# A change to a kernel

A Trainium2 kernel in Tile. Each change is traced through the code before it is run; then its result is given, and at the end why.

## The inputs

From the reference program:

~~~python
D_MODEL = 1024
BATCH = 1
SEQ = 1024
DEPTH = 2
DEC_BATCH = 8
DEC_SEQ = 4
PAST_LEN = 8192
PAGE_SIZE = 128
N_A_LAYERS = DEPTH // 2
N_B_LAYERS = DEPTH - N_A_LAYERS
GROUP_SIZE = 16
N_GROUPS = D_MODEL // GROUP_SIZE
STATE_N = 64
HEAD_DIM = 64
N_HEADS = D_MODEL // HEAD_DIM
N_KV_HEADS = 4
Q_PER_KV = N_HEADS // N_KV_HEADS
WINDOW = 128
D_FF = 4 * D_MODEL
EPS = 1e-6
DT_MIN = 1e-3
DT_MAX = 1e-1
F32 = jnp.float32
kernel_name = "yoco_s5_swa_sink_decoder_step"
_drawn_inputs = setup_inputs
def setup_inputs(seed: int = 0) -> dict:
    key = jax.random.key(seed)
    ks = jax.random.split(key, 32)
    def nrm(k, shape, scale):
        return jax.random.normal(k, shape, F32) * scale
    n_idx = jnp.arange(STATE_N, dtype=F32)
    a_shape = (N_A_LAYERS, N_GROUPS, STATE_N)
    return {
        "x_prompt": nrm(ks[0], (BATCH, SEQ, D_MODEL), 1.0),
        "x_sample": nrm(ks[1], (DEC_BATCH, DEC_SEQ, D_MODEL), 1.0),
        "state_ssm_re": nrm(ks[2], (N_A_LAYERS, DEC_BATCH, N_GROUPS, STATE_N), 0.5),
        "state_ssm_im": nrm(ks[3], (N_A_LAYERS, DEC_BATCH, N_GROUPS, STATE_N), 0.5),
        "cache_k": nrm(ks[4], (DEC_BATCH, WINDOW, N_KV_HEADS, HEAD_DIM), 1.0),
        "cache_v": nrm(ks[5], (DEC_BATCH, WINDOW, N_KV_HEADS, HEAD_DIM), 1.0),
        "norm_mix": 1.0 + nrm(ks[6], (DEPTH, D_MODEL), 0.02),
        "norm_ffn": 1.0 + nrm(ks[7], (DEPTH, D_MODEL), 0.02),
        "ssm_a_re": -0.5 + nrm(ks[8], a_shape, 0.01),
        "ssm_a_im": math.pi * n_idx + nrm(ks[9], a_shape, 0.01),
        "ssm_log_dt": jax.random.uniform(ks[10], (N_A_LAYERS, N_GROUPS), F32,
                                         minval=math.log(DT_MIN), maxval=math.log(DT_MAX)),
        "ssm_b_re": nrm(ks[11], (N_A_LAYERS, N_GROUPS, STATE_N, GROUP_SIZE), (2 * GROUP_SIZE) ** -0.5),
        "ssm_b_im": nrm(ks[12], (N_A_LAYERS, N_GROUPS, STATE_N, GROUP_SIZE), (2 * GROUP_SIZE) ** -0.5),
        "ssm_c_re": nrm(ks[13], (N_A_LAYERS, N_GROUPS, GROUP_SIZE, STATE_N), (2 * STATE_N) ** -0.5),
        "ssm_c_im": nrm(ks[14], (N_A_LAYERS, N_GROUPS, GROUP_SIZE, STATE_N), (2 * STATE_N) ** -0.5),
        "ssm_d": nrm(ks[15], (N_A_LAYERS, D_MODEL), 0.5),
        "ssm_w_glu": nrm(ks[16], (N_A_LAYERS, D_MODEL, 2 * D_MODEL), D_MODEL ** -0.5),
        "kv_norm": 1.0 + nrm(ks[17], (D_MODEL,), 0.02),
        "w_kv": nrm(ks[18], (D_MODEL, 2 * N_KV_HEADS * HEAD_DIM), D_MODEL ** -0.5),
        "k_norm": 1.0 + nrm(ks[19], (HEAD_DIM,), 0.02),
        "w_q": nrm(ks[20], (N_B_LAYERS, D_MODEL, N_HEADS * HEAD_DIM), D_MODEL ** -0.5),
        "q_norm": 1.0 + nrm(ks[21], (N_B_LAYERS, HEAD_DIM), 0.02),
        "attn_sinks": nrm(ks[22], (N_B_LAYERS, N_HEADS), 0.5),
        "w_o": nrm(ks[23], (N_B_LAYERS, N_HEADS * HEAD_DIM, D_MODEL), (N_HEADS * HEAD_DIM) ** -0.5),
        "w_up": nrm(ks[24], (DEPTH, D_MODEL, D_FF), D_MODEL ** -0.5),
        "w_down": nrm(ks[25], (DEPTH, D_FF, D_MODEL), D_FF ** -0.5),
    }
def setup_inputs(seed=0):
    import zlib
    import numpy as np
    out = dict(_drawn_inputs(seed))
    spreads = {}
    factors = {'ssm_a_re': 14.255, 'kv_norm': 2.865, 'k_norm': 2.827, 'q_norm': 8.0, 'attn_sinks': 8.0}
    for name, (base, spread) in spreads.items():
        noise = np.random.default_rng([zlib.crc32(name.encode()), seed]).standard_normal(out[name].shape)
        drawn = base * np.exp(spread * noise) if base else spread * noise
        out[name] = __import__('jax').numpy.asarray(drawn.astype(out[name].dtype))
    for name, factor in factors.items():
        out[name] = (out[name] * factor).astype(out[name].dtype)
    return out
~~~

## The kernel

This version passes the check below. Parts that the changes do not touch are left out, as marked.

~~~python
import math
from contextlib import ExitStack
import numpy as np
from concourse import mybir
import concourse.bass as bass
F=mybir.dt.float32; R=mybir.dt.float32r; I32=mybir.dt.int32
AF=mybir.ActivationFunctionType; OP=mybir.AluOpType
P=128; D=1024; NT=1056; NB=352; NH=528; KT=8; DFF=4096; EPS=1e-6
G=64; LC=8; NCH=128
SLOT=2176
TOK=[128*j for j in range(8)]+[NT-P]
NEG=-1e30
SLOPES=[float(2.0**(-8.0*(h+1)/16)) for h in range(16)]
def host_consts():
# ... lines 15 to 39 left out
    return dict(cst=c,nd=nd,ns=ns,sel=sel)
class Core:
    def __init__(self, ctx, tc, I, consts):
# ... lines 43 to 56 left out
        self.sink=self.sm(16); self.nsink=self.sm(16); self.sinkS=self.sm(4); self.nsinkS=self.sm(4)
# ... lines 58 to 75 left out
    auxtag="aux"
    def bank(self, tag=None):
        tag=tag or self.auxtag
        return self.pp[tag].tile([P,512],F,name="b_"+tag,tag="b_"+tag)
    def slot(self, i, dt=F, shape=(P,SLOT)):
# ... lines 81 to 91 left out
    def load(self, i, ap, kt, m):
        t=self.wt(i,F,(P,kt,m))
        self.nc.sync.dma_start(t,ap)
        return t
    def split(self, i, raw, gam=None, eng=None):
        nc=self.nc; kt,m=raw.shape[1],raw.shape[2]
        hi=self.wt(3+i,R,(P,kt,m)); lo=self.wt(6+i,R,(P,kt,m))
        if gam is None:
# ... lines 100 to 107 left out
    def prep(self, jobs):
        raws={}; ws={}; wid={}; lru=[0,1,2]
        at={}
        for i,j in enumerate(jobs):
            if j.get('w') is None: continue
            c=j.get('wid',lru[0]); lru.remove(c); lru.append(c); wid[i]=c
            at.setdefault(i-j.get('la',3),[]).append((0,i))
            at.setdefault(i-j.get('sa',2),[]).append((1,i))
        def loads(k):
            for o,i in at.get(k,[]):
                if o==0: raws[i]=self.load(wid[i],*jobs[i]['w'])
        def splits(k):
            for o,i in at.get(k,[]):
                if o==1: ws[i]=self.split(wid[i],raws.pop(i),jobs[i].get('gam'),jobs[i].get('eng'))
        return jobs,ws,loads,splits
    def run(self, st):
        jobs,ws,loads,splits=st
        prev=None
        for i,j in enumerate(jobs):
            loads(i)
            if 'pre' in j: j['pre']()
            if prev is not None: prev()
# ... lines 130 to 132 left out
        if prev is not None: prev()
# ... lines 134 to 136 left out
    def mm_tile(self, ps, hi, lo, c0, X, start=True, stop=True, mid=None, kts=None, K=None):
        nc=self.nc; K=K or len(X)
        for k in (kts if kts is not None else range(K)):
            if self.late and k: self.late.pop(0)()
            if len(self.late)>4: self.late.pop(0)()
            if mid is not None: mid(k)
            x=X[k]
            for part,w in ((0,hi),(1,hi),(0,lo)):
                wk=w[:,k,c0:c0+P]
                for nb in range(3):
                    nc.tensor.matmul(ps[nb][:,:NB],wk,x[:,part,nb*NB:(nb+1)*NB],
                        start=start and k==0 and part==0 and w is hi, stop=stop and k==K-1 and w is lo)
    def mm_last(self, ps, hi, lo, c0, X):
        for nb in range(3):
            for k,x in enumerate(X):
                if self.late and k: self.late.pop(0)()
                for part,w in ((0,hi),(1,hi),(0,lo)):
                    self.nc.tensor.matmul(ps[nb][:,:NB],w[:,k,c0:c0+P],x[:,part,nb*NB:(nb+1)*NB],start=k==0 and part==0 and w is hi,stop=k==len(X)-1 and w is lo)
# ... lines 155 to 161 left out
    def xpart(self, x, t, gam, p, eng=None):
        nc=self.nc
        if gam is None:
# ... lines 165 to 169 left out
    def xsq(self, x, first, tmp=None):
        nc=self.nc; tmp=self.sqx if tmp is None else tmp
        if first: nc.scalar.square(self.acc,x)
        else:
            nc.scalar.square(tmp,x)
            nc.vector.tensor_tensor(self.acc,self.acc,tmp,op=OP.add)
    def rms_tok(self):
        nc=self.nc
        ps=self.bank()
        for j in range(9):
            nc.tensor.matmul(ps[:,j:j+1],self.acc[:,TOK[j]:TOK[j]+P],self.ones,start=True,stop=True)
        return self.rstd(ps)
# ... lines 182 to 194 left out
    def s_ops(self, gam, xd, B):
# ... lines 196 to 198 left out
        sc={}
# ... lines 200 to 202 left out
        def hi(j,n,dst,src,g=None):
            op[j][n]=dst
            if g is None: A.copy(dst[:,0],src)
            else: A.mul(dst[:,0],src,g)
            def low():
                if g is None: V.tensor_tensor(dst[:,1],src,dst[:,0].bitcast(F),op=sub)
                else: V.scalar_tensor_tensor(dst[:,1],src,g,dst[:,0].bitcast(F),op0=mult,op1=sub)
            return low
        ga=lambda j: gam[:,2*j:2*j+1]; gb=lambda j: gam[:,2*j+1:2*j+2]
        stt=V.scalar_tensor_tensor
        def diff(j): V.tensor_tensor(sc[j][0],up(2*j),lo(2*j),op=sub)
        def gx(j): A.mul(sc[j][1],up(2*j+1),gb(j))
        def s2(j): stt(sc[j][2],sc[j][0],ga(j),sc[j][1],op0=mult,op1=sub)
        def s4(j): stt(sc[j][0],lo(2*j+1),gb(j),sc[j][2],op0=mult,op1=add)
        def s3(j): stt(sc[j][2],up(2*j),ga(j),sc[j][1],op0=mult,op1=sub)
        def own(j):
            l=[hi(j,'3',xt(2*j+1),sc[j][1]),hi(j,'4',xt(2*j),sc[j][0])]
            for f in l: f()
        def full(j,t12,b,t3):
            diff(j); l5=hi(j,'5',t12[1],sc[j][0],ga(j)); gx(j); l1=hi(j,'1',b[0],lo(2*j),ga(j))
            s2(j); l5(); l6=hi(j,'6',t12[0],sc[j][2]); l2=hi(j,'2',b[1],lo(2*j+1),gb(j))
            l1(); s4(j); l6(); l2(); s3(j); l7=hi(j,'7',t3,sc[j][2]); own(j); l7()
        def ready(m):
            self.xsq(self.x[m],m==0)
            nc.sync.dma_start(xd[m],self.x[m])
            if m==1:
                Z.e=self.g.tile([P,592],F,name="exb",tag="exb")[:,0:NH]
                for j in range(4): sc[j]=[self.ex[:,0:NH],self.ex[:,NH:2*NH],Z.e]
                Z.h=two(12); full(0,two(10),two(B[0]),Z.h[0])
            if m==3: full(1,two(11),two(B[1]),Z.h[1])
        def free(k):
            if k==0:
                t=two(8); diff(2); l5=hi(2,'5',t[1],sc[2][0],ga(2)); gx(2); s2(2); l5(); l6=hi(2,'6',t[0],Z.e); s4(2); l6(); s3(2)
            if k==1:
                t=two(B[2]); l=[hi(2,'1',t[0],lo(4),ga(2)),hi(2,'2',t[1],lo(5),gb(2))]
                for f in l: f()
                own(2)
            if k==2: Z.b=two(B[3]); hi(3,'1',Z.b[0],lo(6),ga(3))()
            if k==3: Z.h=two(1); hi(2,'7',Z.h[0],Z.e)()
            if k==4: Z.t=two(3); diff(3); hi(3,'5',Z.t[1],sc[3][0],ga(3))()
        def late(n):
            if n==0: l2=hi(3,'2',Z.b[1],lo(7),gb(3)); gx(3); s2(3); l6=hi(3,'6',Z.t[0],Z.e); l2(); s4(3); l6()
            if n==1: s3(3); own(3); hi(3,'7',Z.h[1],Z.e)()
        def part(m,a,b,p):
            if (m,'b') not in sc:
                if m//2 not in sc: sc[m//2]=two(B[m//2])
                sc[m,'b']=op[m//2]['12'[m%2]]=sc[m//2][m%2]
            self.xpart(self.x[m][:,a:b],sc[m,'b'][:,:,a:b],gam[:,m:m+1],p)
        def begin(E):
            Z.e=self.g.tile([P,592],F,name="exb",tag="exb")[:,0:NH]
            Z.t=[two(i) for i in (7,9,10,11)]; Z.h=two(12)+two(8)
            w=self.wt(1); a,b=E
            for j,l in enumerate(((self.acc[:,0:NH],self.acc[:,NH:NT],w[:,0:NH]),(self.ex[:,0:NH],self.ex[:,NH:2*NH],Z.e),
                (a[:,0:NH],a[:,NH:NT],b[:,0:NH]),(b[:,NH:NT],b[:,1088:1088+NH],b[:,1088+NH:1088+NT]))): sc[j]=list(l)
            Z.todo=[]; Z.l={}; Z.sq=self.sm(18)
        def ready2(m):
            self.nc.sync.dma_start(xd[m],self.x[m])
            part(m,512,NH,0)
            j=m//2
# ... lines 262 to 275 stand in the diff
            if n<4: s4(n); s3(n); Z.l[n]=[hi(n,'4',Z.o(2*n),sc[n][0]),hi(n,'7',Z.h[n],sc[n][2]),hi(n,'3',Z.o(2*n+1),sc[n][1])]
            else:
                for j in range(4): Z.l[j][n-4]()
        def scale(): V.tensor_tensor(self.rtok,Z.sq[:,0:9],Z.sq[:,9:18],op=add); self.rstd(self.rtok)
        Z.scale=scale; Z.o=xt; Z.part=part; Z.begin=begin; Z.ready=ready2; Z.square=square; Z.late=late2
        return op,ready,free,late,Z
    def mlp_s(self, w_up, w_down, sops, xd, final, EV, OD, TAG, WID, R3, att=False):
        nc=self.nc; V=nc.vector; A=nc.scalar; T=nc.tensor; jobs=[]; Z=lambda:None
        op,ready,free,late=sops[:4]
        hd=self.dp.tile([32,P,NT],F,name="hd")
        wv=w_up.rearrange("(j a k) m -> a k j m",a=2,k=P)
        raw={}; sets={}; S={}
        def load(p):
            ts=[self.wt(0,F,(P,4,256)),self.wt(2,F,(P,4,256))] if p%2==0 else [self.wt(1,F,(P,4,256)),Z.E[0].rearrange("p (j m) -> p j m",j=4)]
            for a in range(2): nc.sync.dma_start(ts[a],wv[a][:,:,256*p:256*p+256])
            raw[p]=ts
        ORD0='1256473'; ORD='1265743'
        def prep(p,n,later=False):
            r1,r2=raw[p]; i=(ORD if p else ORD0).index(n)
            w=self.wt(TAG[i],R,(P,2,4,P)) if i!=2 else Z.w6
            a11,a21,a12,a22=r1[:,:,0:P],r1[:,:,P:256],r2[:,:,0:P],r2[:,:,P:256]
            if n in '56' and (p,1) not in S:
                S[p,1]=Z.s[0]; V.tensor_tensor(Z.s[0],a21,a22,op=OP.add)
            if n=='1': src=a11
            if n=='2': src=a12
            if n=='4': src=a22
            if n=='5': src=Z.s[0]
            if n=='6': src=Z.s[1]; V.tensor_tensor(src,a11,Z.s[0],op=OP.subtract)
            if n=='7': src=Z.s[2]; V.tensor_tensor(src,a21,a11,op=OP.subtract)
            if n=='3': src=Z.s[3]; V.tensor_tensor(src,a12,Z.s[1],op=OP.add)
            A.copy(w[:,0],src)
            sets[p,n]=w
            low=lambda: V.tensor_tensor(w[:,1],src,w[:,0].bitcast(F),op=OP.subtract)
            if later: return low
            low()
        def prod(p,n,js,bank,start,stop,mid=None):
            w=sets[p,n]
            for j in js:
                if mid: mid(j)
                o=op[j][n]
                for part,q in ((0,0),(1,0),(0,1)):
                    for h in range(2):
                        T.matmul(bank[:,h,0:264],w[:,q,j,:],o[:,part,264*h:264*h+264],start=start and j==js[0] and part==0 and q==0,stop=stop and j==js[-1] and q==1,skip_group_check=True)
        v2=lambda ap: ap.rearrange("p (h n) -> p h n",h=2)
        ns=[0,0]
        def tot(a,bank):
            s=self.tqa[:,NH*(ns[0]%2):NH*(ns[0]%2)+NH]; ns[0]+=1
            V.tensor_tensor(v2(s),v2(a),bank[:,:,0:264],op=OP.add); return s
        def emit(s,p,i,h):
            V.scalar_tensor_tensor(s,s,0.0,self.rbc[:,NH*h:NH*h+NH],op0=OP.max,op1=OP.mult)
            q=Z.st[ns[1]%4]; ns[1]+=1
            A.square(q,s); nc.sync.dma_start(hd[2*p+i][:,NH*h:NH*h+NH],q)
        c1,u2,u3=self.sqx[:,0:NH],self.sqx[:,NH:NT],self.ex[:,0:NH]
        def room(k):
            if k==5: t=self.slot(R3[0]); Z.E=[t[:,0:1024],t[:,1088:2112]]; Z.f=[t]
            if k==6: Z.w6=self.slot(R3[1],R)[:,0:1024].rearrange("p (a j m) -> p a j m",a=2,j=4)
            if k==7:
                t=self.slot(R3[2]); Z.E+=[t[:,0:1024]]; Z.f+=[t]
                if att: sops[4].begin(Z.f)
                Z.st=[t[:,1088+NH*i:1088+NH*i+NH] for i in range(2)]+[self.ex[:,NH:2*NH],sops[4].e]
            if k in (5,7): Z.s=[e[:,512*i:512*i+512].rearrange("p (j m) -> p j m",j=4) for e in Z.E[1:3] for i in range(2)]
            if k==6 and not att: prep(0,'5')
        def pair(p):
            b={}
            def q(n): b[n]=self.pp["q"].tile([P,2,512],F,name="b_q",tag="b_q"); return b[n]
            def slot(n):
                def mm(_):
# ... lines 343 to 349 stand in the diff
                        prod(p,'2',range(4),q('2'),True,True)
# ... lines 351 to 357 stand in the diff
                    if n=='5': prod(p,'5',range(4),q('5'),True,True,(lambda j: self.rms_tok() if j==0 else None) if p==0 and not att else None)
                    if n=='4a': prod(p,'4',(0,1),q('4'),True,True)
                    if n=='4b':
                        prod(p,'4',(2,3),b['4'],False,True)
                        def f():
                            emit(b['s'],p,0,0); emit(b['s2'],p,1,1); emit(tot(u3,b['4']),p,1,0)
                        return f
                    if n=='4':
                        prod(p,'4',range(4),q('4'),True,True)
                        return lambda: emit(tot(u3,b['4']),p,1,0)
                    if n=='6':
                        prod(p,'6',range(4),b['A'],False,True)
                        return lambda: A.copy(v2(u2),b['A'][:,:,0:264])
                    if n=='7':
                        prod(p,'7',range(4),b['A'],False,True,(lambda j: self.bcast_tok(self.rtok,self.rbc) if j==2 else None) if p==0 else None)
                        def f():
                            A.copy(v2(u3),b['A'][:,:,0:264])
                            b['s2']=tot(u3,b['5'])
                            if p: emit(b['s2'],p,1,1)
                        return f
                    if n=='3':
                        prod(p,'3',range(4),b['5'],False,True)
                        return lambda: emit(tot(u2,b['5']),p,0,1)
                return mm
            if p==0 and att:
                Y=sops[4]; l2=Y.late
                def m0():
                    self.psum(aux=2,q=2,A=1)
                    while Y.todo: Y.todo.pop(0)()
                    l=[prep(0,n,True) for n in '56']
                    for f in l: f()
                def m2(): l2(2); l2(3); f=prep(0,'4',True); l2(4); f()
                def m3():
                    l2(5); f=prep(0,'7',True); Y.scale(); f()
                def m4(): f=prep(0,'3',True); l2(6); f(); load(1)
                mids=[m0,lambda: (l2(0),l2(1)),m2,m3,m4,lambda: None,lambda: prep(1,'1'),lambda: prep(1,'2')]
                return [dict(mm=slot(n),mid=f) for n,f in zip(('1','2b','5','6','4a','7','4b','3'),mids)]
            if p==0:
                mids=[lambda: (self.psum(aux=2,q=2,A=1),late(0),load(1)),lambda: prep(0,'6'),None,lambda: prep(0,'4'),lambda: late(1),
                    lambda: prep(0,'7'),lambda: prep(0,'3'),lambda: prep(1,'1'),lambda: prep(1,'2')]
                return [dict(mm=slot(n),**({'mid':f} if f else {})) for n,f in zip(('1','2a','5','2b','6','4a','7','4b','3'),mids)]
            def mid(i):
                def f():
                    if i==1 and p<15: load(p+1)
                    if i==2 and p==15: hload(0)
                    if i>4 and p==15: hsplit(0,2*i-10); hsplit(0,2*i-9)
                    if i<5: prep(p,ORD[i+2])
                    elif p<15: prep(p+1,ORD[i-5])
                return f
            return [dict(mm=slot(n),mid=mid(i)) for i,n in enumerate(ORD)]
        hs={}
        def hload(e):
            hs[e]=[self.hl(i) for i in (OD if e%2 else EV)]
            for k in range(4): nc.sync.dma_start(hs[e][k][:,1,:].bitcast(F),hd[4*e+k])
        def xload(m):
            self.x[m]=self.g.tile([P,NT],F,name=f"x{m}",tag=f"x{m}"); nc.sync.dma_start(self.x[m],xd[m])
        def hsplit(e,k):
            t=hs[e][k]; r=t[:,1,:].bitcast(F)
            A.copy(t[:,0,:],r); V.tensor_tensor(t[:,1,:],r,t[:,0,:].bitcast(F),op=OP.subtract)
        def down(e,mp):
            def mm(w):
                pss=[self.acc_tile(),self.acc_tile()]
                if e==0 and mp==0: pss.reverse()
                def ev(j):
                    m=2*mp+j
                    for nb in range(3):
                        xn=self.nb(self.x[m],nb)
                        V.tensor_tensor(xn,xn,pss[j][nb][:,:NB],op=OP.add)
                    if e==7: final(m)
                self.mm_tile(pss[0],w[0],w[1],0,hs[e])
                ev(0)
                (self.mm_last if e==7 and mp==3 else self.mm_tile)(pss[1],w[0],w[1],P,hs[e])
                return lambda: ev(1)
            def mid():
                if e==0 and mp==0:
                    self.psum(aux=2,acc=6)
                    for m in range(8): xload(m)
                if mp==(e==0) and e<7: hload(e+1)
                if mp>1 and e<7: hsplit(e+1,2*mp-4); hsplit(e+1,2*mp-3)
            d=dict(w=(w_down[e*512:(e+1)*512,mp*256:(mp+1)*256].rearrange("(k p) m -> p k m",p=P),4,256),mm=mm,mid=mid)
            if e==0 and mp<3: d['la'],d['sa']=((7,3),(7,1),(3,1))[mp]; d['wid']=WID[mp]
            return d
# ... lines 440 to 446 stand in the diff
        S=self.Ss=[self.slot(i) for i in range(13)]; W=[self.wt(i) for i in range(9)]; X=self.x; ident=self.ident
        mult,add,sub=OP.mult,OP.add,OP.subtract
        x_t=[s[:,0:2048].rearrange("p (r d) -> p r d",r=2) for s in S[9:13]]
        def pc(t,a,n): return t[:,a:a+n]
        v3=lambda ap,g: ap.rearrange("p (g n) -> p g n",g=g)
        E_=[pc(S[i],0,1024).rearrange("p (c g k) -> p c g k",c=2,g=4) for i in (0,1)]
        U_=[v3(pc(S[i],1024,1152),8) for i in (0,1)]
        PT_=[v3(pc(S[i],0,1024),8) for i in (2,3)]
        Q_=[pc(S[i],1024,1152).rearrange("p (c g t e) -> p c g t e",c=2,g=4,t=9) for i in (2,3)]
        T_=[[W[0][:,0:848],W[6][:,0:848]],[S[i][:,0:848] for i in (4,5)]]
        H_=pc(S[4],1024,1096).rearrange("p (c g k) -> p c g k",c=2,g=4)
        dt0=pc(S[5],1024,576); dt1=pc(S[5],1600,576)
        zy=v3(pc(S[6],1088,1088),8)
        zs=v3(pc(S[7],1024,512),4)
        Kd=[pc(S[7],1536+240*i,240) for i in (0,1)]
        pt0=pc(S[8],0,512); pt1=pc(S[8],512,512)
        P_=pc(S[8],1024,1024).rearrange("p (c g t e) -> p c g t e",c=2,g=4,t=8)
        xsb=[v3(W[4],8),v3(W[7],8)]; zt=v3(W[5],8); uf=W[8].rearrange("p (g r c) -> p g r c",g=8,r=8)
        xst=[v3(X[3][:,0:1024],8),v3(X[4][:,0:1024],8)]
        Bd=[W[2][:,256*i:256*i+256].rearrange("p (c g e) -> p c g e",c=2,g=4) for i in (0,1)]
        rt=self.rt; ac=self.accs
        Bg=pc(rt,0,1024).rearrange("p (c g e) -> p c g e",c=2,g=32)
        Cq=pc(rt,1024,1024).rearrange("p (c g e) -> p c g e",c=2,g=32)
        B16=pc(ac,0,1024).rearrange("p (c g e) -> p c g e",c=2,g=32)
        A8=pc(ac,1024,512).rearrange("p (c g e) -> p c g e",c=2,g=32)
        h0=pc(ac,1536,512).rearrange("p (c b g) -> p c b g",c=2,b=8)
        ex=self.ex
        ap9=pc(ex,0,576).rearrange("p (c g t) -> p c g t",c=2,g=32)
        Shi=pc(ex,576,512).rearrange("p (c b g) -> p c b g",c=2,b=8)
        Hf=pc(ex,1088,64).rearrange("p (c g) -> p c g",c=2)
        rho8=pc(ex,1152,32); rp=pc(ex,1184,8); Dg=pc(ex,1192,8); ssq=pc(ex,1200,9)
        dma=nc.sync.dma_start
        W0=W[0]
        dma(W0[0:32,256:258],I['ssm_log_dt'].rearrange("o (a b) -> (o a) b",b=2))
        dma(W0[0:32,0:128],I['ssm_a_re'].rearrange("o (a b) n -> (o a) (b n)",b=2))
        dma(W0[0:32,128:256],I['ssm_a_im'].rearrange("o (a b) n -> (o a) (b n)",b=2))
        nat=[S[k][0:32,0:2048] for k in range(4)]
        for c,nm in ((0,'ssm_b_re'),(1,'ssm_b_im')):
            dma(nat[c],I[nm].rearrange("o (a b) n c -> (o a) (b n c)",b=2))
        g2=W[1][0:2,0:512]
        dma(g2.rearrange("b (a c) -> b a c",c=16),I['norm_mix'][0:1,:].rearrange("o (a b c) -> (o b) a c",b=2,c=16))
        xs=S[4][32:64,0:1024]
        dma(xs,I['x_sample'].rearrange("b t d -> (b t) d"))
        xp=I['x_prompt'][0].rearrange("(k j) d -> k j d",j=8)
        for t in xst: PL.memset(t,0.0)
        def scatter(ft):
            for h in range(2):
                p0=32*(ft%4)+8*h
                dma(xst[ft//4][p0:p0+8,4-4*h:8-4*h,:],I['x_sample'][:,::-1,ft*128:ft*128+128])
        for j in range(4): dma(x_t[j],xp[:,2*j:2*j+2,:]); scatter(j)
        for c,nm in ((0,'ssm_c_re'),(1,'ssm_c_im')):
# ... lines 498 to 527 left out
        pb=self.bank()
# ... lines 529 to 532 left out
        are=pc(pr,0,32); aim=pc(pr,32,32); ldt=pc(pr,64,32); dt=pc(pr,96,32)
# ... lines 534 to 582 left out
        A.activation(pc(W[6],256,256),ra,AF.Sin,scale=-1.0,bias=self.halfpi)
# ... lines 584 to 606 left out
        pt=[pt0,pt1]
        for lo,j in ((2,2),(4,3),(8,4)): grow(PL,B16,lo,lo,sd(j),pt)
        grow(PL,A8,2,2,sd(6),pt)
        f=pc(pr,512,64).rearrange("p (c g) -> p c g",c=2)
        V.tensor_scalar(nr,ab[0],-1.0,None,op0=add)
        V.tensor_tensor(w3,ab[1],aim,op=mult)
        V.tensor_tensor(w2,nr,are,op=mult)
        V.tensor_tensor(w4,ab[1],are,op=mult)
        V.tensor_tensor(nr,nr,aim,op=mult)
        V.tensor_tensor(w2,w2,w3,op=add)
        V.tensor_tensor(w4,w4,nr,op=sub)
# ... lines 618 to 628 left out
        grow(PL,A8,4,4,sd(7),pt)
# ... lines 630 to 637 left out
        pb=self.bank()
# ... lines 639 to 641 left out
        def prelude2():
# ... lines 643 to 647 left out
            A.copy(self.sink,pk[:,0:16]); A.mul(self.nsink,pk[:,0:16],-1.0)
# ... lines 649 to 666 left out
        def s1_p(ft,eng=PL,t=None):
            gs=gsl(ft); t=[a[:,0:448].rearrange("p (g t e) -> p g t e",g=4,t=7) for a in t or pt]
# ... lines 669 to 683 left out
        def s1_e(ft,eng=PL,t=None):
            gs=gsl(ft); t=[a[:,0:448].rearrange("p (g t e) -> p g t e",g=4,t=7) for a in t or pt]
# ... lines 686 to 814 left out
        self.psum(aux=3,s=2,c=1)
# ... lines 816 to 832 left out
        self.psum(aux=5,acc=3); self.new_rt()
# ... lines 834 to 863 left out
    def glu(self, w, final, tail, rest, states, last):
# ... lines 865 to 887 left out
        def job(i):
            m=i//2; gate=i%2==0
            def mm(wt):
# ... lines 891 to 898 left out
                if i==15:
                    wg=last['w']
                    for k in range(9):
# ... lines 902 to 904 left out
                        if k:
                            self.mm_tile(ps,wt[0],wt[1],0,self.zs,kts=(k-1,),K=8)
                            last['free'](k-1)
# ... lines 908 to 919 left out
            d=dict(w=(w[:,c0:c0+P].rearrange("(k p) m -> p k m",p=P),8,P),mm=mm)
            if i==0: d.update(pre=pre,wid=1,eng=nc.gpsimd)
            if i==1: d['mid']=lambda: self.psum(aux=2,acc=6)
            if i==13: d['pre']=lambda: last['load']()
            if i==15: d['mid']=lambda: last['prep']()
            return d
        return [job(i) for i in range(16)]
    def kvq(self, X, qs, vs, out):
# ... lines 928 to 934 left out
        def norm(dst,g,sq):
# ... lines 936 to 956 left out
            return [lambda: A.square(sq(),dst()),ms,spread]+[lambda i=i: bc(i) for i in range(3)]
        nrm=[]
        sc={}
        def norm_row(dst,g):
            if not sc:
                t=self.slot(qs[3],R)
                sc['hi']=t[:,0:NT]; sc['lo']=t[:,NT:2*NT]; sc['b']=self.g.tile([P,592],R,name="exb",tag="exb")[:,0:P]
                A.copy(sc['b'].rearrange("p (h n) -> p h n",h=2),self.bones.unsqueeze(2).to_broadcast([P,2,64]))
            e=self.ex
            rs=[e[:,64:416],e[:,768:1120]]; us=[e[:,416:768],self.tq[3],self.tq[2]]
            def lo(i):
                V.tensor_tensor(self.nb(sc['lo'],i),self.tq[i],self.nb(sc['hi'],i).bitcast(F),op=OP.subtract)
            def sq():
                for i in range(3):
                    d=self.nb(dst(),i)
                    A.square(self.nb(sc['hi'],i),d); PL.tensor_tensor(self.tq[i],d,d,op=OP.mult)
                for i in range(3): lo(i)
            pbs=[None]*3
            def a(i):
                pb=pbs[i]=self.bank()[:,:NB]; r=rs[i%2]; u=us[i]
                T.matmul(pb,sc['b'],self.nb(sc['hi'],i),start=True,stop=False)
                T.matmul(pb,sc['b'],self.nb(sc['lo'],i),start=False,stop=True)
                A.activation(r,pb,AF.Ln,scale=1.0/64,bias=self.epsc)
                A.activation(r,r,AF.Exp,scale=-0.5)
                A.square(u,r)
# ... lines 982 to 995 left out
        def tile(dst,g,w,gam,kt=None,old=False,last=False):
            def mm(wt):
                ps=self.acc_tile()
                def mid(k):
                    if kt==1:
                        if k==1: self.rms_tok()
# ... lines 1002 to 1005 left out
                def evac_n():
                    rest=nrm[:] if kt is None else []
# ... lines 1008 to 1019 left out
            return dict(w=(w.rearrange("(k p) m -> p k m",p=P),8,P),mm=mm,gam=gam)
        vps=[]
        def vjob(h):
# ... lines 1023 to 1047 left out
            return dict(w=(I['w_kv'][512*h:512*h+512,256:512].rearrange("(k p) m -> p k m",p=P),4,256),mm=mm,gam=gkv[:,4*h:4*h+4])
        def q(m):
            if self.q[m] is None:
                t=self.slot(qs[m//2])
                self.q[m]=t[:,0:NT]; self.q[m+1]=t[:,NT:2*NT]
            return self.q[m]
        jobs=[tile(lambda t=t: self.kf[t],self.gqk[:,1:2],I['w_kv'][:,128*t:128*t+128],gkv,kt=t) for t in range(2)]
        jobs+=[vjob(0),vjob(1)]
        nv=len(jobs)+1
        jobs+=[tile(lambda m=m: q(m),self.gqk[:,0:1],I['w_q'][0][:,128*m:128*m+128],gq,old=m>5,last=m==7) for m in range(8)]
        jobs[nv]['sa']=1
        return jobs
    def attn(self, X, out, final, Y):
        nc=self.nc; I=self.I; V=nc.vector; A=nc.scalar; T=nc.tensor; PL=nc.gpsimd
        mult,add,sub=OP.mult,OP.add,OP.subtract
        ident=self.ident; dma=nc.sync.dma_start
        Z=lambda:None
        CH=((0,2),(2,4),(4,6),(6,8))
        def setup():
            f32=lambda ap: ap.bitcast(F)
            Z.ex=self.g.tile([P,592],F,name="exb",tag="exb"); Z.nd=Z.ex[:,0:256]
            Z.K=[self.slot(X[0],R,(P,2,1024)),None]
            Z.Q=[self.slot(X[1],R,(P,4,512)),None]
            t=self.slot(X[3])
            self.sq7=t[:,64:64+NT]
            Z.os=t[:,0:64].rearrange("p (k n) -> p k n",k=2)
            Z.bias=t[:,1152:2176].rearrange("p (h n) -> p h n",h=4)
            t=self.slot(X[4])
            Z.S=[t[:,1040*i:1040*i+1040].rearrange("p (h n) -> p h n",h=4) for i in range(2)]
        def setup2():
            Z.Q[1]=self.slot(X[5],R,(P,4,512)); Z.K[1]=self.slot(X[6],R,(P,2,1024))
            Z.PT=self.slot(X[7])[:,0:2048].rearrange("p (a k n) -> p a k n",a=2,k=2)
            t=self.wt(2)
            Z.Kn=t[:,0:512].rearrange("p (b d) -> p b d",b=8); Z.Vc=t[:,512:1024].rearrange("p (b d) -> p b d",b=8)
            t=self.wt(5)
            Z.Qm=t[:,0:256].rearrange("p (b n) -> p b n",b=8); Z.PTs=t[:,256:512]; Z.ok=t[:,512:1024]
            t=self.wt(8)
            Z.PTn=t[96:128,0:256]; Z.xt=t[:,512:512+288]
            Z.Kc=self.ex[:,0:1024].rearrange("p (b n) -> p b n",b=8)
            Z.ns=self.ex[:,1024:1216]
            Z.Ss=Z.ex[:,256:578].rearrange("p (f n) -> p f n",f=2)
            Z.oh=None
        st=[[self.sm(4) for _ in range(4)] for _ in range(2)]
        sst=self.sm(8)
        def krow(v): return slice(64*(v%2),64*(v%2)+64)
        def build_k(v,p,eng=PL):
            kf=self.kf[v//2][:,0:1024]; a=krow(v); b=krow(v+p); k=Z.K[v%2]
            A.copy(k[b,0,:],kf[a])
            eng.tensor_tensor(k[b,1,:],kf[a],k[a,0,:].bitcast(F),op=sub)
        def build_q(v,hf,i,eng=PL):
            d=Z.Q[hf]; q=self.q[2*v+i][:,512*hf:512*hf+512]
            A.copy(d[0:64,2*i],q[0:64]); A.copy(d[64:128,2*i+1],q[64:128])
            eng.tensor_tensor(d[64:128,2*i],q[0:64],d[0:64,2*i].bitcast(F),op=sub)
            eng.tensor_tensor(d[0:64,2*i+1],q[64:128],d[64:128,2*i+1].bitcast(F),op=sub)
        def build_bias(v):
            for h in range(4): A.mul(Z.bias[:,h,:],Z.nd,SLOPES[4*v+h])
# ... lines 1104 to 1110 stand in the diff
                o=bs[h//2][:,(h%2)*256+k0:(h%2)*256+256]
                for p in range(2):
                    T.matmul(o,q[:,h,qc],Z.K[v%2][:,p,kc],start=p==0,stop=p==1)
            for h in range(4):
                V.tensor_tensor_reduce(S[:,h,k0:256],bs[h//2][:,(h%2)*256+k0:(h%2)*256+256],Z.bias[:,h,k0:256],1.0,-3e38,OP.add,OP.max,mx[:,h:h+1])
            V.scalar_tensor_tensor(nm,mx,-1.0,self.nsink[:,4*v:4*v+4],op0=mult,op1=OP.min)
            live[s]=(S,k0,den,rd,nm)
        def soft(s):
            S,k0,den,rd,nm=live[s]
            for h in range(4):
                A.activation(S[:,h,k0:257],S[:,h,k0:257],AF.Exp,bias=nm[:,h:h+1],accum_out=den[:,h:h+1])
        def norm(s):
            S,k0,den,rd,nm=live[s]
            for h in range(4):
                if h%2==0: V.reciprocal(rd[:,h:h+2],den[:,h:h+2])
                V.tensor_scalar(S[:,h,k0:256],S[:,h,k0:256],rd[:,h:h+1],None,op0=mult)
        def trans(s):
            S,k0,*_=live.pop(s)
            for kb in range(k0//128,2):
                pb=self.bank("pt")
                for h in range(4):
                    T.transpose(pb[:,128*h:128*h+128],S[:,h,128*kb:128*kb+128],ident)
                live[s,kb]=pb
        def copy_p(s):
            if s%8: A.copy(Z.PT[:,s%2,0,:],live.pop((s,0)))
            V.tensor_copy(Z.PT[:,s%2,1,:],live.pop((s,1)))
        def pv(s):
            v,b=divmod(s,8)
            pb=live[s,'o']=self.bank("pv")
            ks=range(0 if b else 1,2)
            for kb in ks:
                for r in range(2):
                    T.matmul(pb[64*r:64*r+64,0:256],self.v[:,b-1+kb,64*v:64*v+64],Z.PT[:,s%2,kb].rearrange("p (k r n) -> p r k n",k=2,r=2)[:,r],
                        start=kb==ks[0],stop=kb==1)
        def split_o(s):
            v,b=divmod(s,8)
            if Z.oh is None: Z.oh=self.g.tile([P,2,2,2,288],R,name="oh",tag="rt")
            n0=128*(b%2); o=Z.oh[:,(b//2)%2]; pb=live.pop((s,'o'))[:,0:256].rearrange("p (k n) -> p k n",k=2)
            A.copy(o[:,0,:,n0:n0+128],pb)
            V.tensor_tensor(o[:,1,:,n0:n0+128],pb,o[:,0,:,n0:n0+128].bitcast(F),op=sub)
            if b==7:
                A.copy(o[:,0,:,256:288],Z.os)
                PL.tensor_tensor(o[:,1,:,256:288],Z.os,o[:,0,:,256:288].bitcast(F),op=sub)
        wts={}
        def oproj(v,c,m):
            n=256 if c<3 else 288
            pb=self.bank("acc"); o=Z.oh[:,c%2,:,:,:n]
            hi,lo=wts[v,m//4]; c0=(m%4)*P
            for k in range(2):
                for part,wt in ((0,hi),(1,hi),(0,lo)):
                    T.matmul(pb[:,:n],wt[:,k,c0:c0+P],o[:,part,k,:],start=k==0 and part==0 and wt is hi,stop=k==1 and wt is lo)
# ... lines 1162 to 1172 left out
        def s_k(v,h):
            r=krow(v)
            if True:
                pb=self.bank("pt")
# ... lines 1177 to 1248 left out
        def w_load(v):
            for h in range(2):
                raws[h]=self.load(h,I['w_o'][0][256*v:256*v+256,512*h:512*h+512].rearrange("(k p) m -> p k m",p=P),2,512)
# ... lines 1252 to 1265 left out
            if b==1 and v: wts[v,0]=self.split(0,raws[0],eng=PL)
            if b%2: outs(1)
            trans(s)
            adds()
            copy_p(s)
            if s>28:
                for m in range(4): final(4*((s+1)%2)+m,256*((s-29)//2),256*((s-29)//2)+256,1)
            i=b if v else b-1
            if i==5: s_norm(v)
            if s+1<32: soft(s+1)
            if s==0: wts[0,0]=self.split(0,raws[0],eng=PL)
            outs(2)
            pv(s)
            adds()
            if s+1<32: norm(s+1)
            outs(2-b%2)
            if s>27:
                for m in range(4): final(4*(s%2)+m,256*((s-28)//2),256*((s-28)//2)+256,0)
            if i==6:
                s_pv(v)
                if v<3: s_load(v+1)
            chunk(s)
            if b in (0,1): build_q(v,1,b)
            if b==2: wts[v,1]=self.split(1,raws[1],eng=PL)
            if v<3:
                if b in (2,3): build_k(v+1,b-2)
                if b in (4,5): build_q(v+1,0,b-4)
                if b==6: build_bias(v+1)
            if s>1 and self.pend: self.pend.pop(0)()
            if s==1: outk(); dma(Z.ns,self.C['ns'])
            if s in (8,16):
                c,nm=(('k_s','cache_k'),('v_s','cache_v'))[s//8-1]
                dma(out[c][:,0:124].rearrange("b p h d -> b (p h d)"),I[nm][:,4:128].rearrange("b p h d -> b (p h d)"))
            if i in (0,1): s_k(v,i)
            if i==2: s_score(v)
            if i==4: s_soft(v)
            if i==5: s_trans(v)
            if b==4 and v<3: w_load(v+1)
            if s==31: adds()
        def ajob(i):
            def mm(w):
                if i==0:
                    self.psum(sc=2,pt=2,pv=1,acc=3); self.auxtag="acc"
                    start()
                for s in range(4*i,4*i+4): step(s)
                return None
            return dict(mm=mm)
        def tail(w):
            n=len(todo)-8
            for i in range(n): outs(1,True); adds()
            for m in range(4): final(4+m,256,512,1)
            for k in (5,6,7): Y.f['room'](k)
# ... lines 1318 to 1325 stand in the diff
    def y_out(self, slots, y_p, y_s):
        nc=self.nc; self.late=[]; n=[0]; bufs=[]
        yp=y_p[0].rearrange("(b p) d -> p b d",p=P); ys=y_s.rearrange("b q d -> q b d")
        def part(m,i):
            c=slice(m*P,m*P+P)
            def go():
                if not bufs: bufs.extend(self.slot(k) for k in slots)
                pb=self.bank(); o=bufs[n[0]%len(bufs)]; n[0]+=1
                if i<2:
                    for j in range(4):
                        nc.tensor.transpose(pb[:,j*P:j*P+P],self.x[m][:,(4*i+j)*P:(4*i+j+1)*P],self.ident)
                    nc.scalar.copy(o[:,0:512],pb)
                    nc.sync.dma_start(yp[:,4*i:4*i+4,c],o[:,0:512].rearrange("p (b n) -> p b n",b=4))
                else:
                    nc.tensor.transpose(pb[0:32,0:P],self.x[m][:,1024:1056],self.ident)
                    nc.scalar.copy(o[0:32,0:P],pb[0:32,0:P])
                    for q in range(4): nc.sync.dma_start(ys[3-q][:,c],o[8*q:8*q+8,0:P])
            return go
        def final(m):
            self.late.extend(part(m,i) for i in range(3))
        return final
def yoco_kernel(tc, I, C, out):
    with ExitStack() as ctx:
        c=Core(ctx,tc,I,C)
        g=c.gcol; st=[]
        XS=[7,9,10,11,12,8,0,2]; H=[1,3,5,4,6]
        xd=c.dp.tile([8,P,NT],F,name="xd")
        B=(7,9,0,2); OD=(1,3,5,4)
        so=c.s_ops(g[:,16:24],xd,B); last={}
        jobs=c.glu(I['ssm_w_glu'][0],so[1],None,lambda: st[1][0](),lambda: st[1][1](),last)
        X1=[None]*8
        def x1(m):
            X1[m]=c.xsplit(c.x[m],XS[m]); c.xsq(c.x[m],m==0)
        up,f=c.mlp_s(I['w_up'][0],I['w_down'][0],so,xd,x1,B,OD,(3,6,None,5,8,4,7),(0,2,1),(5,4,6)); jobs+=up; last.update(f)
        jobs+=c.kvq(X1,H[:4],H[4],out)
        xd1=c.dp.tile([8,P,NT],F,name="xd1")
        so1=c.s_ops(g[:,40:48],xd1,OD)
        up,so1[4].f=c.mlp_s(I['w_up'][1],I['w_down'][1],so1,xd1,c.y_out((8,10,11,12),out['y_p'],out['y_s']),OD,B,(5,8,None,3,6,4,7),(2,0,1),(0,2,6),True)
        jobs+=c.attn(XS,out,so1[4].part,so1[4])
        st.append(c.prep(jobs+up))
        def early():
            _,ws,loads,splits=st[0]
            f=[]
            def first(n):
                if not f: f.append(c.glu_first(lambda: ws[0]))
                f[0](n)
            return first,loads,splits
        st.append(c.ssm([out['re_p'],out['im_p']],[out['re_s'],out['im_s']],early))
        c.run(st[0])
        while c.late: c.late.pop(0)()
_INS=['x_prompt','x_sample','state_ssm_re','state_ssm_im','cache_k','cache_v','norm_mix','norm_ffn','ssm_a_re','ssm_a_im','ssm_log_dt',
      'ssm_b_re','ssm_b_im','ssm_c_re','ssm_c_im','ssm_d','ssm_w_glu','kv_norm','w_kv','k_norm','w_q','q_norm','attn_sinks','w_o','w_up','w_down']
_OUTS=[('y_p',(1,1024,1024)),('y_s',(8,4,1024)),('re_p',(1,1,64,64)),('im_p',(1,1,64,64)),('k_p',(1,128,4,64)),('v_p',(1,128,4,64)),
       ('re_s',(1,8,64,64)),('im_s',(1,8,64,64)),('k_s',(8,128,4,64)),('v_s',(8,128,4,64))]
def kernel(**inputs):
# ... lines 1381 to 1384 left out
    arrays,I,C,out={},{},{},{}
    for name in _INS:
        a=np.ascontiguousarray(inputs[name])
        arrays[f"in_{name}_dram"]=a
        I[name]=nc.dram_tensor(f"in_{name}_dram",a.shape,mybir.dt.from_np(a.dtype),kind="ExternalInput").ap()
# ... lines 1390 to 1398 left out
~~~

## The check

Each version is built for the chip and then run in the instruction-level simulator with its race detector on. The run must end, and the outputs must be finite and agree with the reference within bounds. A version can fail by a data race, a semaphore race, a deadlock, NaN or inf, wrong values, a read of memory that it has not written, or a refusal by the build. The simulator fills memory that was never written with NaN and refuses most reads of bytes that still belong to an earlier tile. Tile gives a tile its slot at its first write; tiles of one tag take their slots in the order in which the code first writes them, while other ready work may be reordered; a deadlock over slots is found when the kernel is built.

## Change 1, to the kernel above

~~~diff
--- before.py
+++ after.py
@@ -262,14 +262,14 @@
             if m%2: gx(j); diff(j); l5=hi(j,'5',Z.t[j][1],sc[j][0],ga(j))
             part(m,512,NH,1)
             for _ in range(2-m%2): Z.todo and Z.todo.pop(0)()
-            for i in {4:(0,1),5:(2,3,4),6:(5,6),7:(7,8)}.get(m,()): square(i)
+            for i in {4:(0,),5:(1,2),6:(3,),7:(4,5)}.get(m,()): square(i)
             if m%2:
                 l=[]
                 def a(): s2(j); l.append(hi(j,'6',Z.t[j][0],sc[j][2]))
                 Z.todo+=[a,l5,lambda: l[0]()]
         def square(i):
             f,j=divmod(i,9)
-            pb=self.bank(("pt","sc")[i%2] if f==0 else "aux")
+            pb=self.bank(("pt","sc")[i%2] if i<6 else "aux")
             for k in range(4): nc.tensor.transpose(pb[:,P*k:P*k+P],self.x[4*f+k][:,TOK[j]:TOK[j]+P],self.ident)
             A.activation(pb,pb,AF.Square,accum_out=Z.sq[:,i:i+1])
         def late2(n):
@@ -343,7 +343,7 @@
                     if n=='1':
                         b['A']=self.pp["A"].tile([P,2,512],F,name="b_A",tag="b_A")
                         def m1(j):
-                            for i in range(3 if j else 0): sops[4].square(6+3*j+i)
+                            for i in ((6,),(7,8),(9,),(10,))[j]: sops[4].square(i)
                         prod(p,'1',range(4),b['A'],True,True,m1 if p==0 and att else None)
                         return lambda: A.copy(v2(c1),b['A'][:,:,0:264])
                     if n=='2':
@@ -351,7 +351,7 @@
                         return lambda: emit(tot(c1,b['2']),p,0,0)
                     if n=='2a': prod(p,'2',range(3),q('2'),True,True)
                     if n=='2b':
-                        if att: prod(p,'2',range(4),q('2'),True,True,lambda j: None)
+                        if att: prod(p,'2',range(4),q('2'),True,True,lambda j: [sops[4].square(i) for i in (11+2*j,12+2*j)[:2-j//3]])
                         else: prod(p,'2',(3,),b['2'],False,True)
                         def f(): b['s']=tot(c1,b['2'])
                         return f
@@ -440,7 +440,7 @@
         for p in range(16): jobs+=pair(p)
         for e in range(8):
             for mp in range(4): jobs.append(down(e,mp))
-        return jobs,dict(load=lambda: load(0),prep=lambda i=None: [prep(0,n) for n in ('12' if i is None else '12'[i])],free=lambda k: (free(k),room(k)),room=room)
+        return jobs,dict(load=lambda: load(0),prep=lambda i=None: [prep(0,n,i is not None) for n in ('12' if i is None else '12'[i])],free=lambda k: (free(k),room(k)),room=room)
     def ssm(self, out_p, out_s, early):
         nc=self.nc; I=self.I; V=nc.vector; A=nc.scalar; PL=nc.gpsimd; T=nc.tensor
         self.psum(aux=8)
@@ -1104,7 +1104,7 @@
         live={}
         def scores(s,tag="sc"):
             v,b=divmod(s,8); k0=0 if b else 128; S=Z.S[s%2]; mx,nm,den,rd=st[s%2]
-            V.tensor_copy(S[:,:,256],self.sink[:,4*v:4*v+4])
+            A.copy(S[:,:,256],self.sink[:,4*v:4*v+4])
             bs=[self.bank(tag) for _ in range(2)]
             q=Z.Q[b//4]; qc=slice(128*(b%4),128*(b%4)+128); kc=slice(128*(b-1)+k0,128*b+128)
             for h in range(4):
@@ -1318,8 +1318,9 @@
             Y.f['load']()
             for m in range(9):
                 if m<8: outs(1,True); adds()
+                if m in (4,5): low()
                 if m<8: Y.ready(m)
-                if m in (3,4): Y.f['prep'](m-3)
+                if m in (3,4): low=Y.f['prep'](m-3)[0]
             self.auxtag="aux"; self.new_rt()
             return None
         return [ajob(i) for i in range(8)]+[dict(mm=tail)]
~~~

### Trace

1. The hunks, in order.
(a) `ready2`: tail squares become m=4:(0,), 5:(1,2), 6:(3,), 7:(4,5).
(b) `square`: the bank tag is "pt"/"sc" for i<6, otherwise "aux".
(c) Slot '1', p=0, att: `m1` runs squares (6,), (7,8), (9,), (10,).
(d) Slot '2b', att: the mid runs `(11+2*j,12+2*j)[:2-j//3]`.
(e) `prep` entry: passes `i is not None` as `later`, so the low half is returned.
(f) `scores`: the copy of sinks into `S[:,:,256]` moves from VectorE to ScalarE.
(g) `tail`: `low()` runs at m=4 and 5, and is taken from `prep(...)[0]` at m=3 and 4.

2. Is every column of `Z.sq` (18 wide) written exactly once? The tail gives 0; 1,2; 3; 4,5. Slot '1' gives j=0: 6; j=1: 7,8; j=2: 9; j=3: 10. Slot '2b' gives j=0: 11,12; j=1: 13,14; j=2: 15,16; and at j=3 `2-3//3`=1, so 17 alone. That is 0..17 with none repeated. `divmod(17,9)` is (1,8), and TOK has nine entries. Both `prod` calls use `range(4)`, so the four-entry tuple index is in range. This closes.

3. Does `scale` run after all eighteen? It sums `Z.sq[:,0:9]` and `Z.sq[:,9:18]`, and is called in `m3`, the mid of the fourth att job, '6'. Squares end inside the `mm` of the second job, '2b'. The third job, '5', lies between. Tile sees ScalarE's accumulator writes before VectorE's read and supplies the wait. The first use of `rbc` in an emit comes later still: '2b' returns only `tot`, and the emits are in '4b' and later. `bcast_tok` runs within '7'. Closed.

4. Do the bank tags exist when used? `ajob(0)` opens `psum(sc=2,pt=2,pv=1,acc=3)`, eight banks, with no "aux". Squares 0..5 run in `tail`, before `m0`, and take pt, sc, pt, sc, pt, sc. Square 6 and later need "aux", opened by `m0` with `psum(aux=2,q=2,A=1)`: 2 + 2·2 + 2 = 8 banks. Does a job's mid precede its `mm`? The run lines are left out, but `down` opens `acc=6` in its mid and calls `acc_tile` in its `mm`, which requires mid first. The old test `f==0` would have sent 6..8 to closed pools; the new test `i<6` matches the new split. Closed.

5. Do squares read `x` while it is still the residual? `square` reads `self.x[4*f+k]`: 0..8 read x[0..3], and 9..17 read x[4..7]. In `late2`, `Z.o` is `xt`, whose definition is left out; by `own` it supplies homes for operands '3' and '4', and the names suggest it reuses the x slots. Suppose it does. `l2(0)` and `l2(1)` are the mid of job '2b' and claim homes 0..3. Squares 6,7,8, the last squares that read x[0..3], were issued in slot '1', one job earlier. Squares 11..17 in '2b' run after those claims, but read only x[4..7]. Homes 4..7 are claimed by `l2(2)` and `l2(3)` in `m2`, the mid of the next job. So each x tile has its last square read before its replacement is first written. Even under the harsher reading of `xt`, this closes.

6. Are x[4..7] final at square 9? `tail` calls `ready(7)` after the last `outs`/`adds`, and slot '1' follows. Squares 0..5 need only x[0..3], and begin at m=4 as before. `begin` and the `Z.s`/`Z.E` scratch do not name the x tiles. Closed.

7. Can the aux rotation stall for ever? Each square makes four transposes into one bank, and a ScalarE activation in place is its last access. Square i+2 needs the release of square i, whose activation sits earlier in the ScalarE queue. In '2b', ScalarE first has the `l2` copies. If these need x[0..3] released, the PE readers of those tiles were issued in the previous job. `q('2')` is requested before `prod` starts, and its two-bank tile differs from aux. No wait points forward. Closed.

8. Do transposes inside an open accumulation group harm it? By the Trainium skill's PSUM page, `first_mm` clears bits over the one 2 KiB bank that contains the output. Squares write aux banks; `prod` accumulates in A or q banks. Two live tiles occupy different banks, so no partial sum is cleared. The square output is fp32, a 4-byte write to PSUM by ScalarE, which is legal. Closed.

9. Is the deferred low half complete? `prep(0,'1',True)` at m=3 does `A.copy(w[:,0],src)`, sets `sets[0,'1']`, and returns `low`. At m=4 `low()` writes `w[:,1]`, then `low` is rebound to '2', which runs at m=5. Indexing `'12'[i]` gives a one-letter string, so the list has one element and `[0]` is callable. At m=3 no `low()` is called, so the unbound name is never used. With `i=None`, `later` is False and the halves are written at once, so `last['prep']()` in glu is unchanged.

10. Do source and destination live until m=5? Sources are a11 and a12 of `raw[0]`, in wt(0) and wt(2). `load(1)` comes in `m4`, far later; `begin` takes wt(1) in `room(7)`, before the loop. Destinations are TAG[0]=5 and TAG[1]=8, first written by ScalarE at the same point as before. `Z.s` is untouched by '1' and '2'. The products '1' and '2' are in later jobs, so both halves precede the PE reads. VectorE's `low` depends only on earlier copies and loads. Closed.

11. Is the ScalarE sink copy legal and ordered? It is fp32 SBUF to SBUF, [P,4] with output step 260, and `A.copy` writes `self.sink` itself in `prelude2`, before attention. `soft` reads `S[:,h,k0:257]` on the same engine. Queue order alone would not be trusted: the skill's VectorE page reports a ScalarE result read stale by the next op without a semaphore. Here Tile generates the dependency. The next round's overwrite of column 256 must follow `soft` of s-2, which wrote that column, and that instruction is earlier in program order. The copy keeps its place as first access in `scores`, so the slot order is unchanged. `tensor_tensor_reduce` writes only k0:256. Closed.

12. Weighing. No fault was found. The riskiest new accesses are squares 11..17 reading x[4..7] after `l2(0)` and `l2(1)`; `m2`, which delays `l2(2)` and `l2(3)` to the next job, closes them. The left-out `xt` and run lines leave a small doubt. The forecast is that the version passes.

Verdict before the run: it passes the check (chance of passing: 90 in 100).

### Result

The version passed the check.

## Why change 1 passed

A near version deadlocked:

~~~text
DeadlockException: Deadlock detected!
Tile W1_15347 (needed by I-15348, InstDMACopy from kernel.py::290) is waiting for a slot of tag 'W1' (without tag= or offset=, a tile's tag is its name) of pool 'g' (bufs=1); all of that tag's slots are held by W1_14935.
Tile xo4_15229 (needed by I-15230, InstTensorCopy from kernel.py::205) is waiting for a slot of tag 'x4' of pool 'g' (bufs=1); all of that tag's slots are held by x4_7375.
Tile b_aux_15273 (needed by I-15274, InstMatmult from kernel.py::273) is waiting for a slot of tag 'b_aux' (without tag= or offset=, a tile's tag is its name) of pool 'ps_aux' (bufs=2); all of that tag's slots are held by b_aux_15249, b_aux_15261.
[cut]
~~~

From that version to this one:

~~~diff
--- before.py
+++ after.py
@@ -344,5 +344,5 @@
                         b['A']=self.pp["A"].tile([P,2,512],F,name="b_A",tag="b_A")
                         def m1(j):
-                            if j: sops[4].square(5+j)
+                            for i in ((6,),(7,8),(9,),(10,))[j]: sops[4].square(i)
                         prod(p,'1',range(4),b['A'],True,True,m1 if p==0 and att else None)
                         return lambda: A.copy(v2(c1),b['A'][:,:,0:264])
@@ -352,9 +352,9 @@
                     if n=='2a': prod(p,'2',range(3),q('2'),True,True)
                     if n=='2b':
-                        if att: prod(p,'2',range(4),q('2'),True,True,lambda j: sops[4].square(9+j))
+                        if att: prod(p,'2',range(4),q('2'),True,True,lambda j: [sops[4].square(i) for i in (11+2*j,12+2*j)[:2-j//3]])
                         else: prod(p,'2',(3,),b['2'],False,True)
                         def f(): b['s']=tot(c1,b['2'])
                         return f
-                    if n=='5': prod(p,'5',range(4),q('5'),True,True,(lambda j: [sops[4].square(i) for i in (13+j,17)[:1+(j==3)]] if att else self.rms_tok() if j==0 else None) if p==0 else None)
+                    if n=='5': prod(p,'5',range(4),q('5'),True,True,(lambda j: self.rms_tok() if j==0 else None) if p==0 and not att else None)
                     if n=='4a': prod(p,'4',(0,1),q('4'),True,True)
                     if n=='4b':
~~~

The place most likely to break is a square that still reads an x tile after that tile's tag is claimed for an operand. The message names `xo4` waiting on tag `x4`, held by `x4_7375`. So `Z.o(4)` claims `x4` through `hi(n,'4',Z.o(2*n),...)` with n=2. That is `l2(2)`, in `m2`, the mid of the third job, '5'.

In the passing version squares 9 and 10 run in slot '1' and 11 to 17 in '2b', so every square's read of x[4..7] precedes `m2`. The line that secures this is `for i in (11+2*j,12+2*j)[:2-j//3]` in '2b'.

The near version ran 9 to 12 in '2b' and 13 to 17 in '5', after `m2` had claimed `x4`. Its squares 13 to 17 transpose x[4..7], so `x4` could not be released before them. The message shows the `xo4` copy waiting on `x4`, and a `b_aux` matmul from `square` waiting while both aux slots are held. Likely the copy heads the ScalarE queue and the squares' `A.activation`, which would free aux, sit behind it. The 'W1' wait of the load is likely a consequence; the printed cut does not pin it.

The rule, from the check's statement and the message: a slot is given at the tile's first write, and only after its holder is released.

On a chip. No chip run of this version is shown, and a pass in the simulator leaves that open.

The trace in hindsight. The forecast was right. Step 5 decided it: squares 11 to 17 run in '2b' and homes 4 to 7 are claimed by `l2(2)` and `l2(3)` in the next job's mid. It rested on the left-out `xt`, read as reusing the x slots; the near version's message (`xo4`, tag 'x4') confirms that. Step 7 reached the aux part of the cycle.

Step 9 holds as written. Step 2's recount agrees: 6 in the tail, 5 in '1', 7 in '2b', 18 in all. Step 4 rested on left-out run lines for mid before `mm`; the pass settles that as far as the build is concerned.

When reads of a tile are rescheduled across jobs, check that the last read is issued before the mid that first writes another tile of the same tag, or that no copy waiting on that release stands in an engine's queue ahead of work that the read itself needs.
